# A change to a kernel

A Trainium2 kernel in Tile. Each change is traced through the code before it is run; then its result is given, and at the end why.

## The inputs

From the reference program:

~~~python
D_MODEL = 1024
BATCH = 1
SEQ = 256
DEPTH = 2
N_MIXERS = 2
ROPE_THETA = 500000.0
ROT_DIM = 16
Q_BLOCK = 128
NORM_EPS = 1e-6
NEG_INF = -1e30
DA_HEAD_DIM = 64
DA_V_DIM = 2 * DA_HEAD_DIM
DA_HEADS = D_MODEL // DA_V_DIM
NSA_HEAD_DIM = 64
NSA_HEADS = D_MODEL // NSA_HEAD_DIM
NSA_KV_GROUPS = 2
NSA_HEADS_PER_GROUP = NSA_HEADS // NSA_KV_GROUPS
NSA_CMP_BLOCK = 32
NSA_CMP_STRIDE = 16
NSA_CMP_HIDDEN = 4 * NSA_HEAD_DIM
NSA_SEL_BLOCK = 64
NSA_TOP_N = 16
NSA_WINDOW = 512
NSA_FORCE = 1e4
NSA_IN_DIM = NSA_HEADS * NSA_HEAD_DIM + 6 * NSA_KV_GROUPS * NSA_HEAD_DIM + 3 * NSA_HEADS
MOE_GROUPS = 4
MOE_EXPERTS_PER_GROUP = 8
MOE_EXPERTS = MOE_GROUPS * MOE_EXPERTS_PER_GROUP
MOE_TOP_K = 2
MOE_HIDDEN = D_MODEL // 4
N_MEM = 256
MLSTM_HEADS = 4
MLSTM_HEAD_DIM = D_MODEL // 16
MLSTM_WIDTH = MLSTM_HEADS * MLSTM_HEAD_DIM
MLSTM_CHUNK = 64
MLSTM_CONV = 4
CONF_CHANNELS = D_MODEL // 4
CONF_KERNEL = 31
FOX_HEADS = 8
FOX_HEAD_DIM = D_MODEL // 16
FOX_BLOCK = 128
def setup_inputs(seed=0):
    out = dict(first_inputs(seed))
    for name, value in second_inputs(seed + 1).items():
        if name != "x":
            out[name + "_2"] = value
    return out
def setup_inputs(seed=0):
    import zlib
    import numpy as np
    out = dict(_drawn_inputs(seed))
    spreads = {}
    factors = {'nsa_cmp_pos': 4.171,
     'nsa_cmp_b1': 8.0,
     'moe_b_group': 4.867,
     'moe_b_expert': 2.715,
     'mlstm_conv_b_2': 3.1,
     'mlstm_b_i_2': 64.0,
     'conf_ln_w_2': 3.873,
     'conf_ln_b_2': 2.941,
     'norm_xattn_w_2': 4.175,
     'norm_mem_w_2': 3.564,
     'norm_final_w_2': 8.416,
     'norm_ffn_w_2': 3.726}
    for name, (base, spread) in spreads.items():
        noise = np.random.default_rng([zlib.crc32(name.encode()), seed]).standard_normal(out[name].shape)
        drawn = base * np.exp(spread * noise) if base else spread * noise
        out[name] = __import__('jax').numpy.asarray(drawn.astype(out[name].dtype))
    for name, factor in factors.items():
        out[name] = (out[name] * factor).astype(out[name].dtype)
    return out
~~~

## The kernel

This version passes the check below. Parts that the changes do not touch are left out, as marked.

~~~python
import math
from contextlib import ExitStack
import concourse.bass as bass
import concourse.tile as tile
from concourse import mybir
from concourse.bass import ds
import concourse._compat as _compat
def _warn_once_fixed(msg, *args, **kwargs):
    kwargs.pop("level", None)
_compat.warn_once_per_call_stack = _warn_once_fixed
_compat.log.warn_once_per_call_stack = _warn_once_fixed
try:
# ... lines 13 to 22 left out
OP = mybir.AluOpType
AX = mybir.AxisListType
PSUM = bass.MemoryType.PSUM
NEG = -1e30
CAP = 64
# ... lines 28 to 62 left out
class Kernel:
# ... lines 64 to 70 left out
        if key is not None and key in self.ready:
# ... lines 72 to 89 left out
    def cols(self, w, c0, n):
        return self.get(8, n, [(None, w.rearrange("(p j) n -> p j n", j=8)[:, :, c0:c0 + n])])
    def rows(self, w, c, n=2):
        return self.get(n, w.shape[1], [(None, w[c * 128:(c + n) * 128, :].rearrange("(j p) n -> p j n", p=128))])
    def pieces(self, specs):
        for key, a, b, srcs, perm in specs:
            src = self.get(a, b, srcs, key=key)
            h = max(1, 1024 // b)
            for i in range(0, a, h):
# ... lines 99 to 103 left out
                if perm:
                    for c in range(2):
                        pv = lambda z: z.rearrange("p j (c h d) -> p j c h d", c=2, h=2)[:, :, c]
                        sv = s.rearrange("p j (h c d) -> p j h c d", c=2, h=2)[:, :, :, c]
                        self.nc.scalar.activation(pv(hi), sv, AF.Copy)
                        eng.tensor_tensor(out=pv(lo), in0=sv, in1=pv(hi).bitcast(F32), op=OP.subtract)
                else:
                    self.nc.scalar.activation(hi, s, AF.Copy)
# ... lines 112 to 114 left out
                    if m:
                        self.nc.gpsimd.tensor_tensor(out=fl[:, h * b - m:], in0=fs[:, h * b - m:],
                                                     in1=fh[:, h * b - m:], op=OP.subtract)
                    if m < h * b:
                        self.nc.vector.tensor_tensor(out=fl[:, :h * b - m], in0=fs[:, :h * b - m],
                                                     in1=fh[:, :h * b - m], op=OP.subtract)
# ... lines 121 to 139 left out
    def cspec(self, key, w, c0, n=256, perm=False):
        return key, 8, n, [(None, w.rearrange("(p j) n -> p j n", j=8)[:, :, c0:c0 + n])], perm
    def rspec(self, key, w, c, n=2):
        return key, n, w.shape[1], [(None, w[c * 128:(c + n) * 128, :].rearrange("(j p) n -> p j n", p=128))], False
    def mm3(self, out, l, r, start, stop):
        mm = self.nc.tensor.matmul
        mm(out, l[0], r[0], start=start, stop=False, skip_group_check=True)
        mm(out, l[0], r[1], start=False, stop=False, skip_group_check=True)
        mm(out, l[1], r[0], start=False, stop=stop, skip_group_check=True)
    def split_act(self, hi, lo, src):
        self.nc.scalar.activation(hi, src, AF.Copy)
        self.nc.vector.tensor_tensor(out=lo, in0=src, in1=hi.bitcast(F32), op=OP.subtract)
    def setup(self):
# ... lines 153 to 184 left out
        V = nc.vector
        self.ident = c.tile([128, 128], F32, name="ident")
        V.tensor_scalar(self.ident, jp, 0.0, None, op0=OP.is_equal)
        self.identb = c.tile([128, 128], BF, name="identb")
        V.tensor_copy(self.identb, self.ident)
        self.cmask = c.tile([128, 128], BF, name="cmask")
        V.tensor_scalar(self.cmask, jp, 0.0, NEG, op0=OP.is_gt, op1=OP.mult)
        self.before = c.tile([128, 128], BF, name="before")
        V.tensor_scalar(self.before, jp, 0.0, None, op0=OP.is_gt)
        self.tri = c.tile([128, 256], F32, name="tri")
        V.memset(self.tri, 1.0)
        V.tensor_scalar(self.tri[:, 0:128], jp, 0.0, None, op0=OP.is_ge)
# ... lines 197 to 231 left out
        V.tensor_copy(self.cb, ca[:, :, None].to_broadcast([128, 8, 32]))
        self.pidx = pidx
    def rope_tables(self, psum, P):
        nc, c, V, A = self.nc, self.const, self.nc.vector, self.A
# ... lines 236 to 250 left out
        V.tensor_scalar(ang, pos, freq, None, op0=OP.mult)
# ... lines 252 to 254 left out
        V.tensor_scalar(n, n, big, None, op0=OP.subtract)
# ... lines 256 to 267 left out
        V.tensor_tensor(out=a2, in0=a2, in1=ang, op=OP.max)
# ... lines 269 to 272 left out
        for o in (0, 64):
            V.tensor_scalar(self.swap[:, o:o + 8], self.ident[:, o + 8:o + 16], -1.0, None, op0=OP.mult)
            V.tensor_copy(self.swap[:, o + 8:o + 16], self.ident[:, o:o + 8])
    def rope(self, dst, src, n, ps):
        nc, V = self.nc, self.nc.vector
        nc.tensor.matmul(ps, self.swap, src, start=True, stop=True)
        cb = self.cosT[:, None, :].to_broadcast([128, n, 256])
        sb = self.sinT[:, None, :].to_broadcast([128, n, 256])
        V.tensor_tensor(out=dst, in0=src, in1=cb, op=OP.mult)
        V.tensor_tensor(out=src, in0=ps, in1=sb, op=OP.mult)
        V.tensor_tensor(out=dst, in0=dst, in1=src, op=OP.add)
    def ada(self, l, s, bcast=None, slack=False):
        nc, V = self.nc, self.nc.vector
# ... lines 286 to 303 left out
        nc.scalar.activation(m, ps, AF.Copy)
# ... lines 305 to 313 left out
        else:
            for b in range(2):
# ... lines 316 to 321 left out
                nc.scalar.activation(bcast[:, b * 512:(b + 1) * 512], ps, AF.Copy)
# ... lines 323 to 327 left out
        V = self.nc.vector
# ... lines 329 to 346 left out
    def diag(self, r, d=None):
        d = d or self.tmp.tile([128, 2, 128], F32, name="diag", tag="diag", bufs=1)
        for t in range(2):
            self.nc.vector.tensor_scalar(d[:, t], self.ident, r[:, t:t + 1], None, op0=OP.mult)
# ... lines 351 to 366 left out
    def scaled_hl(self, hi, lo, ps, scale):
        self.nc.scalar.activation(hi, ps, AF.Copy, scale=scale)
        self.nc.vector.scalar_tensor_tensor(lo, ps, scale, hi.bitcast(F32), op0=OP.mult, op1=OP.subtract)
    def norm_T(self, banks, hl, scale, bias=None, d=None):
        nc, V = self.nc, self.nc.vector
        d = d or self.diag(self.rstd())
        for j in range(8):
# ... lines 374 to 383 left out
            else:
                nc.scalar.activation(z, ps, AF.Identity, scale=sj, bias=bias[:, j:j + 1])
                nc.scalar.activation(hi, z, AF.Copy)
            V.tensor_tensor(out=lo, in0=z, in1=hi.bitcast(F32), op=OP.subtract)
    def norm_f(self, banks, f, r, scale, bias=None):
        nc, V = self.nc, self.nc.vector
# ... lines 390 to 452 left out
        V = self.nc.vector
# ... lines 454 to 467 left out
        nc, V = self.nc, self.nc.vector
        V.tensor_reduce(nmx, ps, axis=AX.X, op=OP.max, negate=True)
# ... lines 470 to 474 left out
    def add_mask(self, s):
        self.nc.tensor.matmul(s[:, 0:384].rearrange("p (b k) -> p b k", k=128)[:, 0::2, :], self.identb,
                              self.cmask[:, None, :].to_broadcast([128, 2, 128]), start=False, stop=True,
                              skip_group_check=True)
    def causal_softmax(self, s, pool, bufs=2):
        nc, V = self.nc, self.nc.vector
# ... lines 481 to 483 left out
        for qt in range(2):
# ... lines 485 to 494 left out
    def transposed(self, ps, pool, a0, a1, bufs=2):
        nc = self.nc
        pt = ps.tile([128, 512], F32, name="pt", tag="pt", bufs=bufs)[:, 0:384].rearrange("p (a b) -> p a b", a=3)
        nc.tensor.transpose(pt[:, 0], a0, self.ident)
        for kt in range(2):
            nc.tensor.transpose(pt[:, 1 + kt], a1[:, kt * 128:(kt + 1) * 128], self.ident)
        aT = pool.tile([128, 3, 128], F32, name="aT", tag="aT", bufs=4)
        nc.scalar.activation(aT, pt, AF.Copy)
        return aT
    def diff(self, g1):
        nc, V, A, tc = self.nc, self.nc.vector, self.A, self.tc
# ... lines 506 to 508 left out
        with ExitStack() as ph:
# ... lines 510 to 520 left out
            with ExitStack() as ph1:
# ... lines 522 to 539 left out
                def raws(p, scale):
                    raw = P1.tile([128, 2, 256], F32, name="raw", tag="raw", bufs=2)
                    nc.scalar.activation(raw, p, AF.Copy, scale=scale)
                    return raw
                def roped(key, raw):
                    d = P1.tile([128, 2, 256], F32, name="qk", tag="qk", bufs=4)
                    self.rope(d, raw, 2, mm())
                    QK[key] = d
                def proj(u):
# ... lines 549 to 559 left out
                    nc.scalar.activation(v, p, AF.Copy)
# ... lines 561 to 563 left out
                def qk(h):
# ... lines 565 to 568 left out
                    for qt in range(2):
                        for cc in range(2):
                            r = slice(64 * cc, 64 * cc + 64)
                            nc.tensor.matmul(s[:, cc, 128 * qt:128 + 256 * qt], q[r, hh, qt * 128:(qt + 1) * 128],
                                             k[r, hh, :128 * (qt + 1)], start=qt == 0, stop=False,
                                             skip_group_check=True)
# ... lines 575 to 582 left out
                def tr(h):
                    aw = S.pop(h)
                    pt = ps.tile([128, 3, 128], F32, name="pt", tag="pt", bufs=1)
                    nc.tensor.transpose(pt[:, 0], aw[0], self.ident)
                    for kt in range(2):
                        nc.tensor.transpose(pt[:, 1 + kt], aw[1][:, kt * 128:(kt + 1) * 128], self.ident)
                    aT = P1.tile([128, 3, 128], F32, name="aT", tag="aT", bufs=2)
                    nc.scalar.activation(aT, pt, AF.Copy)
# ... lines 591 to 601 left out
                def norm(u):
# ... lines 603 to 608 left out
                    o = P.tile([128, 4, 128], F32, name="on", tag="on", bufs=2)
                    V.tensor_tensor(out=o, in0=po, in1=r[:, :, None].to_broadcast([128, 4, 128]), op=OP.mult)
                    on[u] = o
                def post(u, p):
                    for q in range(2):
                        for t in range(2):
                            nc.tensor.transpose(p[:, q, t * 128:(t + 1) * 128], on[u][:, 2 * q + t], self.ident)
# ... lines 616 to 626 left out
                V.tensor_tensor(out=nlam, in0=ls[:, 1:2], in1=ls[:, 0:1], op=OP.subtract)
                V.tensor_scalar(nlam, nlam, lam_init, None, op0=OP.subtract)
# ... lines 629 to 677 left out
    def route_prep(self, n, scale, shift, pb):
        V = self.nc.vector
        if shift is not None:
            for j in range(8):
                self.nc.tensor.matmul(pb[:, 0:n], shift[:, j:j + 1].to_broadcast([128, 128]), self.rw[:, j, 0:n],
# ... lines 683 to 685 left out
        V.tensor_tensor(out=rw, in0=rw, in1=scale[:, :, None].to_broadcast([128, 8, n]), op=OP.mult)
    def route_rows(self, n, xT, banks, pl, fill=None):
        self.pl = pl.rearrange("p (t n) -> p t n", t=2)
        def after(t):
# ... lines 690 to 692 left out
            for g in range(2):
                for j in range(4):
                    self.nc.tensor.transpose(pts[g][:, j], self.x[:, t, 4 * g + j::8], self.ident)
            for g in range(2):
                if t and g == 0:
                    self.nc.vector.tensor_copy(xT[:, t, 0:4], pts[g])
                else:
                    self.nc.scalar.activation(xT[:, t, 4 * g:4 * g + 4], pts[g], AF.Copy)
# ... lines 701 to 709 left out
        V, pl = self.nc.vector, self.pl
# ... lines 711 to 724 left out
        V = self.nc.vector
        V.tensor_scalar(self.rsc, self.modT[:, 6 * l + 4], 1.0, None, op0=OP.add)
        V.tensor_tensor(out=self.rsc, in0=self.rsc, in1=self.normT[:, 2 * l + 1], op=OP.mult)
        self.route_prep(36, self.rsc, self.modT[:, 6 * l + 3], pb)
    def rank_slots(self, P, ps, sel, selb, n, between):
        nc, V = self.nc, self.nc.vector
# ... lines 731 to 737 left out
        V.scalar_tensor_tensor(slot, rk, 1.0, sel, op0=OP.add, op1=OP.mult)
# ... lines 739 to 741 left out
        nc, V = self.nc, self.nc.vector
        over = P.tile([128, 2, n], F32, name="over")
        V.tensor_scalar(over, slot, float(cap), None, op0=OP.is_ge)
# ... lines 745 to 750 left out
    def normed_rows(self, P, xnh, xnl, tiles=(0, 1)):
        nc = self.nc
        for t in range(2):
            r = self.rr[:, t:t + 1]
            nc.scalar.activation(xnh[:, t], self.x[:, t], AF.Copy, scale=r)
            if t in tiles:
                xf = P.tile([128, 1024], F32, name="xf", bufs=len(tiles))
                nc.scalar.activation(xf, self.x[:, t], AF.Copy, scale=r)
                nc.gpsimd.tensor_tensor(out=xnl[:, t], in0=xf, in1=xnh[:, t].bitcast(F32), op=OP.subtract)
    def top2(self, P, le, n, iota):
        V = self.nc.vector
# ... lines 762 to 766 left out
        for i in range(2):
# ... lines 768 to 773 left out
            if i == 0:
                V.tensor_tensor(out=d, in0=m8[:, :, 1], in1=m8[:, :, 0], op=OP.subtract)
# ... lines 776 to 778 left out
        self.nc.scalar.activation(P.tile([128, 1], F32, name="warm"), self.zero, AF.Silu)
        return oh, e
    def chosen(self, P, oh, n):
        V = self.nc.vector
        sel = P.tile([128, 2, n], F32, name="sel")
        V.tensor_tensor(out=sel, in0=oh[0], in1=oh[1], op=OP.add)
# ... lines 785 to 788 left out
        V = self.nc.vector
        w0 = P.tile([128, 2], F32, name="w0")
        w1 = P.tile([128, 2], F32, name="w1")
        V.tensor_scalar(w0, e, 1.0, None, op0=OP.add)
# ... lines 793 to 795 left out
        V.tensor_tensor(out=w1, in0=w0, in1=e, op=OP.mult)
# ... lines 797 to 801 left out
    def general(self, ov, n, hT, scale, shift, combo, wg, wu, wd, ff, gate):
        nc, V, tc = self.nc, self.nc.vector, self.tc
        nch = ff // 256
        with ExitStack() as ph:
# ... lines 806 to 808 left out
            with tc.If(flag > 0):
                self.norm_f(self.banks(ps, *[("gT", 1)] * 8), hT, self.rr, scale, shift)
                with tc.For_i(0, n, 1) as e:
                    fe = nc.values_load(ov[0:1, ds(e, 1)], min_val=0, max_val=1)
                    with tc.If(fe > 0):
                        acc = [[ps.tile([128, 512], F32, name=f"gacc{t}{h}") for h in range(2)] for t in range(2)]
                        for c in range(nch):
                            pt = ps.tile([128, 2, 256], F32, name="gpt")
                            for t in range(2):
# ... lines 818 to 829 left out
                                for q in range(2):
                                    nc.tensor.transpose(pt[:, q, t * 128:(t + 1) * 128], sg[:, q::2], self.ident)
                            aT = P.tile([128, 2, 256], F32, name="gaT")
                            nc.scalar.activation(aT, pt, AF.Copy)
# ... lines 834 to 858 left out
    def moe(self, l, g2, more, mid=None, late=None):
        nc, V, A, tc = self.nc, self.nc.vector, self.A, self.tc
        wg, wu, wd = A["moe_w_gate"][l], A["moe_w_up"][l], A["moe_w_down"][l]
        with ExitStack() as ph:
# ... lines 863 to 872 left out
            def onehot(o):
                t_ = PO.tile([128, 2, 4, CAP], F32R, name="oho", tag="oho", bufs=2)
                for t in range(2):
                    V.tensor_tensor(out=t_[:, t], in0=self.iota[:, None, 0:CAP].to_broadcast([128, 4, CAP]),
                                    in1=slot[:, t, 4 * o:4 * o + 4, None].to_broadcast([128, 4, CAP]), op=OP.is_equal)
# ... lines 878 to 892 left out
            def prep(p, pt):
                o, q = divmod(p, 2)
                oh = OHS[o][:, :, q * 128:(q + 1) * 128].bitcast(F32)
                for t in range(2):
                    nc.tensor.transpose(pt[:, t * 128:(t + 1) * 128], oh[:, t], self.ident)
# ... lines 898 to 953 left out
            def gate_up(p):
# ... lines 955 to 957 left out
                for i, nm in enumerate("gu"):
                    for j in range(8):
                        for ex in range(2):
                            c0 = (2 * q + ex) * CAP
                            nc.tensor.matmul(pgu[64 * ex:64 * ex + 64, i], HT[o][:, j, c0:c0 + CAP],
# ... lines 963 to 969 left out
            def tr(p):
                sg = AT[p]
                pt = ps.tile([128, 2, 256], F32, name="pat", tag="y0")
                for q in range(2):
                    nc.tensor.transpose(pt[:, q, 0:128], sg[:, q::2], self.ident)
                aT = P.tile([128, 2, 128], F32, name="aT", tag="maT", bufs=2)
                nc.scalar.activation(aT, pt[:, :, 0:128], AF.Copy)
                AT[p] = aT
            YY = {}
            def down(p):
# ... lines 980 to 990 left out
                for h in range(2):
                    nc.scalar.activation(yh[:, h], y[h], AF.Copy)
                    V.tensor_tensor(out=yl[:, h], in0=y[h], in1=yh[:, h].bitcast(F32), op=OP.subtract)
# ... lines 994 to 1035 left out
    def nsa(self, g1, more_ctx, more):
        nc, V, A, ada = self.nc, self.nc.vector, self.A, self.ada_fill
        w_in, w_out = A["nsa_w_in"][0], A["nsa_w_out"][0]
        w_in3 = w_in.rearrange("(p j) n -> p j n", j=8)
        def two(key, c0, c1, perm=False):
            return key, 8, 256, [(lambda z: z[:, :, 0:128], w_in3[:, :, c0:c0 + 128]),
# ... lines 1042 to 1048 left out
        with ExitStack() as ph:
# ... lines 1050 to 1076 left out
            def raws(p, scale=1.0):
                raw = P1.tile([128, 2, 256], F32, name="raw", tag="raw")
                nc.scalar.activation(raw, p, AF.Copy, scale=scale)
                return raw
            def roped(d, raw):
                self.rope(d, raw, 2, mm())
            def proj(i):
                p = mm()
                yield from self.features(("q", i), p, hT)
                raw = raws(p, 0.125)
                yield
                d = P1.tile([128, 2, 256], F32, name="q", tag="q", bufs=3)
                roped(d, raw)
# ... lines 1090 to 1093 left out
            def cmp_attn(B):
                for g in range(2):
# ... lines 1096 to 1104 left out
                    V.tensor_tensor(out=pcx, in0=sv[:, :, 0], in1=cm[:, :, None, :].to_broadcast([128, 2, 4, 32]),
# ... lines 1106 to 1108 left out
                    V.tensor_tensor(out=pcf, in0=pcf, in1=mx[:, :, None].to_broadcast([128, 8, 32]), op=OP.subtract)
# ... lines 1110 to 1115 left out
                    V.tensor_tensor(out=m4, in0=m4, in1=rv[:, :, None].to_broadcast([128, 2, 4]), op=OP.mult)
                    V.tensor_tensor(out=pcf, in0=pcf, in1=mx[:, :, None].to_broadcast([128, 8, 32]), op=OP.mult)
                    PC[B, g] = pcx
                    yield
                for g in range(2):
                    pt = mm()
                    for t in range(2):
                        nc.tensor.transpose(pt[:, 0, t * 128:(t + 1) * 128],
                                            PC[B, g][:, t].rearrange("p c n -> p (c n)"), self.ident)
                    pcT = P1.tile([128, 256], F32, name="pcT", tag=f"pcT{g}", bufs=1)
                    nc.scalar.activation(pcT, pt[:, 0], AF.Copy)
                    PC[B, g] = pcT
                    yield
            with ExitStack() as pa:
# ... lines 1130 to 1135 left out
                nc.scalar.activation(kcv, p, AF.Copy)
                idr = PA.tile([128, 2, 2, 64], F32, name="idr")
                for r in range(2):
                    V.tensor_copy(idr[:, :, r], self.ident.rearrange("p (g d) -> p g d", g=2))
                sel = PA.tile([128, 2, 32], F32, name="sel")
                i4 = self.ident.rearrange("p (v h q) -> p v h q", v=2, h=2)
                V.tensor_tensor(out=sel, in0=i4[:, :, 0], in1=i4[:, :, 1], op=OP.add)
                blk = PA.tile([128, 4], F32, name="blk")
                V.tensor_reduce(blk, self.ident.rearrange("p (c n) -> p c n", n=32), axis=AX.X, op=OP.add)
                p = mm()
                nc.tensor.transpose(p[:, 0, 0:32], posr, self.ident[0:32, 0:32])
# ... lines 1147 to 1152 left out
                for v in range(2):
# ... lines 1154 to 1157 left out
                    for i in range(2):
                        ab[v, i] = PA.tile([128, 8, 34], F32, name=f"ab{v}{i}")
                        V.memset(ab[v, i][:, :, 32:34], 0.0)
                        for par in range(2):
                            r = slice(64 * par, 64 * par + 64)
                            src = pr[r].rearrange("p g (m r q) -> p r (g m) q", q=2, r=8)[:, :, :, par]
                            V.tensor_tensor(out=ab[v, i][r, :, 0:32], in0=src,
                                            in1=posT[r, v, i, :, None].to_broadcast([64, 8, 32]), op=OP.add)
                drain(ks)
                raw = raws(p)
# ... lines 1168 to 1170 left out
                roped(ksw, raw)
                drain(vs)
                nc.scalar.activation(vsw, p, AF.Copy)
# ... lines 1174 to 1187 left out
                nc.scalar.activation(part, hid, AF.Copy)
# ... lines 1189 to 1199 left out
                nc.scalar.activation(gr, pg[:, 0], AF.Copy)
# ... lines 1201 to 1208 left out
                for i, tb in enumerate((self.cosT, self.sinT)):
                    for t in range(2):
                        nc.tensor.transpose(p[:, t, 8 * i:8 * i + 8], tb[0:8, t * 128:(t + 1) * 128],
                                            self.ident[0:8, 0:8])
# ... lines 1213 to 1215 left out
                co = cs[:, :, 0, None, :].to_broadcast([128, 2, 4, 8])
                si = cs[:, :, 1, None, :].to_broadcast([128, 2, 4, 8])
# ... lines 1218 to 1220 left out
                V.tensor_tensor(out=a1, in0=r4[0], in1=r4[1], op=OP.subtract)
                V.tensor_tensor(out=a2, in0=r4[2], in1=r4[3], op=OP.add)
                p = ps.tile([128, 2, 256], F32, name="pgt", tag="pt", bufs=2)
                for t in range(2):
                    nc.tensor.transpose(p[:, t, 0:128], gr[:, t * 128:(t + 1) * 128], self.ident)
# ... lines 1226 to 1228 left out
                for ch in range(2):
                    nc.tensor.transpose(pt[:, 0, ch * 64:ch * 64 + 64], hs[:, ch * 128:(ch + 1) * 128],
                                        self.ident[0:64, 0:64])
# ... lines 1232 to 1237 left out
                for ch in range(2):
                    V.tensor_copy(hv[:, ch, :, :, 0:16], pv_[:, ch, 1, :, None, :].to_broadcast([128, 2, 4, 16]))
# ... lines 1240 to 1253 left out
                for g in range(2):
                    V.tensor_tensor(out=vb[:, g], in0=pc[:, g, None, 0:64].to_broadcast([128, 4, 64]),
                                    in1=blk[:, :, None].to_broadcast([128, 4, 64]), op=OP.mult)
# ... lines 1257 to 1260 left out
            def qk(n):
# ... lines 1262 to 1264 left out
                for qt in range(2):
                    for g in range(2):
                        r = slice(64 * g, 64 * g + 64)
                        nc.tensor.matmul(s[:, g, 128 * qt:128 + 256 * qt], Q[c][r, qt * 128:(qt + 1) * 128],
                                         ksw[r, i, :128 * (qt + 1)], start=qt == 0, stop=False, skip_group_check=True)
# ... lines 1270 to 1348 left out
    def mem_prep(self, l, bank):
        nc, V = self.nc, self.nc.vector
        m, d = self.memd
        for i in range(4):
# ... lines 1353 to 1357 left out
            for q in range(2):
# ... lines 1359 to 1361 left out
                else:
                    nc.scalar.activation(self.mT[:, j], pt[:, q], AF.Copy, scale=self.nmemT[:, l, j:j + 1])
            yield
    def mem_kv(self, l, c, bank):
# ... lines 1366 to 1378 left out
        if c < 2:
            nc.scalar.activation(self.mk[:, 2 * c:2 * c + 2], p, AF.Copy)
        else:
            nc.scalar.activation(self.mv[:, :, (c - 2) * 256:(c - 1) * 256], p, AF.Copy)
        yield
    def xattn(self, l):
        nc, V, A = self.nc, self.nc.vector, self.A
        w_q, w_o = A["xattn_w_q_2"][l], A["xattn_w_o_2"][l]
        with ExitStack() as ph:
# ... lines 1388 to 1403 left out
            def proj(u):
# ... lines 1405 to 1407 left out
                nc.scalar.activation(q, p, AF.Copy)
# ... lines 1409 to 1424 left out
            def tr(h):
                p = S.pop(h)
                pt = ps.tile([128, 2, 256], F32, name="pt", tag="pt", bufs=2)
                for mt in range(2):
                    for qt in range(2):
                        nc.tensor.transpose(pt[:, mt, qt * 128:(qt + 1) * 128], p[:, qt, mt * 128:(mt + 1) * 128],
                                            self.ident)
                AT[h] = P.tile([128, 2, 256], F32, name="pT")
                nc.scalar.activation(AT[h], pt, AF.Copy)
# ... lines 1434 to 1441 left out
            fill = Filler(proj(0), proj(1), *([self.mem_prep(1, lambda: mm().rearrange("p a b -> p (a b)"))]
                                              if l == 0 else []))
            for n in range(6):
                if n < 4:
                    fill.need(lambda: n in Q)
                    att(n)
                fill.step(1 + n // 2)
                if n >= 2:
                    pv(n - 2)
                fill.step(n // 2)
                if 1 <= n <= 4:
                    tr(n - 1)
                if n == 4:
                    acc = [[mm().rearrange("p a b -> p (a b)") for _ in range(2)],
                           [ps.tile([128, 512], F32, name="acc", tag="s", bufs=2) for _ in range(2)]]
                    o = self.out_proj("o", 4, oT, acc)
                if n >= 4:
                    next(o)
            drain(o)
            if l == 0:
                kv = self.mem_kv(1, 0, lambda: next(self.banks(ps, ("pt", 2))))
                for _ in range(4):
                    next(kv)
                self.add_x(acc)
                drain(kv)
                return
            self.route_prep(8, self.nffnT[:, 1], None, None)
            xT = P.tile([128, 2, 8, 128], F32, name="xT", bufs=1)
            bk = self.banks(ps, ("pt", 2), ("pt", 2), ("mm", 3), ("mm", 3))
            pl = ps.tile([128, 512], F32, name="pl", tag="po", bufs=1)
            self.add_x(acc, after=self.route_rows(8, xT, bk, pl))
            self.route_logits(8, xT, False)
            self.prime()
            for z in self.moe2_specs()[2:2 + len(self.slots)]:
                self.ahead(*z[:4])
    def ffn(self):
        nc, V, A = self.nc, self.nc.vector, self.A
        wg, wu, wd = A["ffn_w_gate_2"][0], A["ffn_w_up_2"][0], A["ffn_w_down_2"][0]
        n = wg.shape[1] // 256
        with ExitStack() as ph:
            specs = []
            for i in range(n + 1):
                if i < n:
                    specs += [self.cspec(("g", i), wg, i * 256), self.cspec(("u", i), wu, i * 256)]
                if i:
                    specs.append(self.rspec(("d", i - 1), wd, 2 * (i - 1)))
            self.feed(ph, specs, 4)
            P = self.pool("ffn", 2, ctx=ph)
            hT = (P.tile([128, 8, 256], F32R, name="hTh", bufs=1), P.tile([128, 8, 256], F32R, name="hTl", bufs=1))
            ps = self.pool("ffnps", psum=True, ctx=ph)
            self.norm_T(self.banks(ps, *[(f"acc{t}{h}", 1) for t in range(2) for h in range(2)], *[("gu", 4)] * 4),
                        hT, self.nffnT[:, 0])
            acc = [[ps.tile([128, 512], F32, name=f"acc{t}{h}") for h in range(2)] for t in range(2)]
            AT = {}
            def down(i):
                aT = AT.pop(i)
                w = [self.piece(("d", i))[0] for _ in range(2)]
                for t in range(2):
                    for h in range(2):
                        for q in range(2):
                            self.mm3(acc[t][h], tuple(z[:, q, t * 128:(t + 1) * 128] for z in aT),
                                     tuple(z[:, h * 512:(h + 1) * 512] for z in w[q]), i + q == 0,
                                     i == n - 1 and q == 1)
            for i in range(n):
                pp = []
                for nm in "gu":
                    p = ps.tile([128, 2, 256], F32, name="pgu", tag="gu", bufs=4)
                    drain(self.features((nm, i), p, hT))
                    pp.append(p)
                sg = P.tile([128, 2, 256], F32, name="sg")
                nc.scalar.activation(sg, pp[0], AF.Silu)
                V.tensor_tensor(out=sg, in0=pp[1], in1=sg, op=OP.mult)
                AT[i] = (P.tile([128, 2, 256], F32R, name="ah"), P.tile([128, 2, 256], F32R, name="al"))
                self.split_act(AT[i][0], AT[i][1], sg)
                if i >= 1:
                    down(i - 1)
            down(n - 1)
            kv = self.mem_kv(1, 1, lambda: next(self.banks(ps, ("gu", 4))))
            for _ in range(4):
                next(kv)
# ... lines 1522 to 1531 stand in the diff
                       ("conf_ln_w_2", 2), ("conf_ln_b_2", 2), ("mlstm_norm_w_2", 2)):
            src = A[key][l]
            pat = "(c p) -> c p" if len(src.shape) == 1 else "k (c p) -> (k c) p"
            nc.gpsimd.dma_start(self.mrows[r0:r0 + n], src.rearrange(pat, p=128))
            r0 += n
        for key, n in (("mlstm_b_i_2", 4), ("mlstm_b_f_2", 4), ("fox_b_f_2", 8)):
            b = A[key]
            nc.gpsimd.dma_start(self.mbias[:, c0:c0 + n],
                                bass.AP(tensor=b.tensor, offset=b.offset + l * n, ap=[[0, 128], [1, n]]))
            c0 += n
    def mixer(self, l, first=None):
        nc, V, A = self.nc, self.nc.vector, self.A
        w_in, w_out = A["w_in_2"][l], A["w_out_2"][l]
        w_in3 = w_in.rearrange("(p j) n -> p j n", j=8)
        with ExitStack() as ph:
            specs = [self.cspec(("glu", i), w_in, 1032 + i * 256) for i in (1, 0)]
            specs.append(("gates", 8, 128, [(lambda z: z[:, :, 0:64], w_in3[:, :, 968:1032]),
                                            (lambda z: z[:, :, 64:128], w_in3[:, :, 3024:3088])], False))
            specs += [self.cspec(("qk", i), w_in, i * 256) for i in range(2)]
            specs += [self.cspec(("mvo", i), w_in, 512 + i * 256) for i in range(2)]
            for i in range(2):
                specs += [self.cspec(("fq", i, k), w_in, 1544 + 512 * k + 256 * i) for k in range(2)]
                specs.append(self.cspec(("fv", i), w_in, 2568 + 256 * i))
            specs += [self.rspec(("o", c // 2), w_out, c) for c in range(0, 8, 2)]
            if l:
                self.feed(ph, specs, 4)
            ps = self.pool("mixps", psum=True, ctx=ph)
            P = self.pool("mix", ctx=ph)
            cat = self.alloc_hl(P, [128, 8, 256], "cat")
            hT = self.alloc_hl(P, [128, 8, 256], "hT")
            cv = P.tile([128, 90], F32, name="cv")
            rows, bias = self.mrows, self.mbias
            def mm():
                return ps.tile([128, 2, 256], F32, name="mm", tag="mm", bufs=3)
            def bank():
                return mm().rearrange("p a b -> p (a b)")
            def scores():
                return ps.tile([128, 2, 512], F32, name="s", tag="s", bufs=1)
            def col(base, stride=1):
# ... lines 1571 to 1577 stand in the diff
            mvo, fv = (g.rearrange("p (t n) -> p t n", t=2) for g in self.gb)
            u = P.tile([128, 2, 286], F32, name="u")
            hc = P.tile([128, 2, 256], F32, name="hc")
            num = P.tile([128, 2, 4, 64], F32, name="num")
            den = P.tile([128, 2, 4], F32, name="den")
            D = set()
            if l == 0:
                for _ in self.banks(ps, ("pt", 2), ("pt", 2), ("s", 1)):
                    pass
                drain(self.mem_prep(0, bank))
                first()
                kv = self.mem_kv(0, 0, bank)
                for _ in range(4):
                    next(kv)
                self.feed(ph, specs, 4)
            bk = self.banks(ps, *[("pt", 2)] * 2, ("po", 1), ("s", 1), *[("mm", 3)] * 2, *[("pt", 2)] * 2)
            self.norm_T(bk, hT, self.nmixT[:, l])
            if l == 0:
                drain(kv)
            def glu():
                V.memset(u[:, :, 0:30], 0.0)
                for i in (1, 0):
                    p = mm()
                    yield from self.features(("glu", i), p, hT)
                    if i == 1:
                        nc.scalar.activation(u[:, :, 30:286], p, AF.Sigmoid)
                        yield
                V.tensor_tensor(out=u[:, :, 30:286], in0=p, in1=u[:, :, 30:286], op=OP.mult)
            def conv_glu():
                for q in range(2):
                    V.tensor_scalar(hc[:, q], u[:, q, 0:256], ccw(q, 0), ccb(q), op0=OP.mult, op1=OP.add)
                for k in range(1, 31):
                    for q in range(2):
                        V.scalar_tensor_tensor(hc[:, q], u[:, q, k:k + 256], ccw(q, k), hc[:, q], op0=OP.mult,
                                               op1=OP.add)
# ... lines 1613 to 1620 stand in the diff
                p = mm()
                for t in range(2):
                    nc.tensor.transpose(p[:, t, 0:128], gT[:, t * 128:(t + 1) * 128], self.ident)
                G = P.tile([128, 2, 16], F32, name="G")
                for i in range(2):
# ... lines 1626 to 1651 stand in the diff
                nc.tensor.matmul(pc[:, 1, 0:4], self.tri[:, 0:128], nl[:, 1, 0:4], start=False, stop=True)
                nM = P.tile([128, 2, 4], F32, name="nM")
                V.tensor_copy(eM, pc[:, :, 0:4])
                yield
                for a in range(2):
                    s = scores()
                    for i in range(2):
                        self.add_u(s[:, i], 2 * a + i, True)
                        self.add_mask(s[:, i])
                    for qt in range(2):
                        sq = s[:, :, 128 * qt:128 + 256 * qt]
                        m = nM[:, qt, 2 * a:2 * a + 2]
                        V.tensor_reduce(m, sq, axis=AX.X, op=OP.max)
                        V.tensor_scalar(m, m, 0.0, -1.0, op0=OP.max, op1=OP.mult)
                        for i in range(2):
                            nc.scalar.activation(Wm[:, 2 * a + i, 128 * qt:128 + 256 * qt], sq[:, i], AF.Exp,
                                                 bias=m[:, i:i + 1])
                    yield
                V.tensor_tensor(out=eM, in0=eM, in1=nM, op=OP.add)
                nc.scalar.activation(eM, eM, AF.Exp)
            def conv_qk():
                for i in range(2):
                    p = mm()
                    yield from self.features(("qk", i), p, hT)
                    for q in range(2):
                        c = 2 * i + q
                        x, y = p[:, q], mqk[:, c]
                        V.tensor_scalar(y, x, mcw(c, 3), mcb(c), op0=OP.mult, op1=OP.add)
                        for k in range(3):
                            d = 3 - k
                            V.scalar_tensor_tensor(y[:, d:], x[:, :256 - d], mcw(c, k), y[:, d:], op0=OP.mult,
                                                   op1=OP.add)
                    yield
                nc.scalar.activation(mqk, mqk, AF.Silu)
            def rows_proj(key, i, dst, act=AF.Copy):
                p = mm()
                yield from self.tokens((key, i), p, hT)
                nc.scalar.activation(dst[:, :, i * 256:(i + 1) * 256], p, act)
                D.add((key, i))
                yield
            FQ, S, AT, PO = {}, {}, {}, {}
            def fox_proj(i):
                for k in range(2):
                    p = mm()
                    yield from self.features(("fq", i, k), p, hT)
                    d = P.tile([128, 2, 256], F32, name="fqk", tag="fqk", bufs=4)
                    nc.scalar.activation(d, p, AF.Copy, scale=1.0 if k else 0.125)
                    FQ[i, k] = d
                    yield
            def qk(n):
                if n < 2:
                    s = scores()
                    for qt in range(2):
                        for i in range(2):
                            r = slice(64 * i, 64 * i + 64)
                            nc.tensor.matmul(s[:, i, 128 * qt:128 + 256 * qt], mqk[r, n, qt * 128:(qt + 1) * 128],
                                             mqk[r, 2 + n, :128 * (qt + 1)], start=True, stop=True)
                    aw = []
                    for i in range(2):
                        w = P.tile([128, 2, 256], F32, name="S", tag="p", bufs=4).rearrange("p a b -> p (a b)")
                        for qt in range(2):
                            z = slice(128 * qt, 128 + 256 * qt)
                            V.scalar_tensor_tensor(w[:, z], s[:, i, z], 0.125, Wm[:, 2 * n + i, z], op0=OP.mult,
                                                   op1=OP.mult, accum_out=den[:, qt, 2 * n + i:2 * n + i + 1])
                        aw.append((w[:, 0:128], w[:, 128:384]))
                    S[n] = aw
                    return
                c = n - 2
                fill.need(lambda: (c // 2, 1) in FQ)
                q, k = FQ[c // 2, 0][:, c % 2], FQ[c // 2, 1][:, c % 2]
                s = scores()
                for qt in range(2):
                    for i in range(2):
                        r = slice(64 * i, 64 * i + 64)
                        nc.tensor.matmul(s[:, i, 128 * qt:128 + 256 * qt], q[r, qt * 128:(qt + 1) * 128],
                                         k[r, :128 * (qt + 1)], start=qt == 0, stop=False, skip_group_check=True)
                for i in range(2):
                    self.add_u(s[:, i], 4 + 2 * c + i, False)
                aw = self.causal_softmax(s, P, 4)
                for qt in range(2):
# ... lines 1732 to 1737 left out
            def pv(n):
                aT = AT.pop(n)
                if n < 2:
# ... lines 1741 to 1746 left out
                    nc.scalar.activation(num[:, :, 2 * n:2 * n + 2], po, AF.Copy)
# ... lines 1748 to 1758 left out
            def mlstm_end():
# ... lines 1760 to 1766 left out
                V.tensor_tensor(out=nv, in0=nv, in1=r[:, :, None].to_broadcast([128, 8, 64]), op=OP.mult)
                sq = P.tile([128, 8, 64], F32, name="msq", tag="raw")
# ... lines 1769 to 1772 left out
                V.tensor_tensor(out=nv, in0=nv, in1=r[:, :, None].to_broadcast([128, 8, 64]), op=OP.mult)
# ... lines 1774 to 1777 left out
                for c in range(2):
                    for t in range(2):
                        nc.tensor.transpose(p[:, c, t * 128:(t + 1) * 128], nr[:, t, c * 128:(c + 1) * 128], self.ident)
# ... lines 1781 to 1783 left out
            def conf_end():
                p = mm()
                for c in range(2):
                    for t in range(2):
                        nc.tensor.transpose(p[:, t, c * 128:(c + 1) * 128], hc[:, c, t * 128:(t + 1) * 128], self.ident)
# ... lines 1789 to 1797 left out
                cr = P.tile([128, 2, 256], F32, name="cr", tag="raw")
                for t in range(2):
                    V.tensor_scalar(cr[:, t], p[:, t], ag[:, t, 0:1], r[:, t:t + 1], op0=OP.subtract, op1=OP.mult)
                yield
                p = mm()
                for c in range(2):
                    for t in range(2):
                        nc.tensor.transpose(p[:, c, t * 128:(t + 1) * 128], cr[:, t, c * 128:(c + 1) * 128], self.ident)
                d = P.tile([128, 2, 256], F32, name="cd", tag="raw")
# ... lines 1807 to 1811 left out
            nc.tensor.transpose(pr[:, 0, 0:90], rows[0:90], self.ident[0:90, 0:90])
# ... lines 1813 to 1817 left out
            fill = Filler(conv_qk(), *[rows_proj("mvo", i, mvo, AF.Sigmoid if i else AF.Copy) for i in range(2)],
# ... lines 1819 to 1858 left out
    def moe2_specs(self):
# ... lines 1860 to 1862 left out
        def down(e, th):
            c0, n = TH[th]
            for k in range(n // 256):
                yield (("d", e, th, k), 2, 1024,
                       [(None, A["moe_w_down_2"][0, e, c0:c0 + n].rearrange("(p j) d -> p j d", j=n // 128)
                         [:, 2 * k:2 * k + 2])], False)
        for i, (e, th) in enumerate(stages):
            c0, n = TH[th]
            for nm, w in (("g", A["moe_w_gate_2"]), ("u", A["moe_w_up_2"])):
                specs += [((nm, e, th, k), 2, n,
                           [(None, w[0, e].rearrange("(p j) n -> p j n", j=8)[:, 2 * k:2 * k + 2, c0:c0 + n])], False)
# ... lines 1874 to 1877 left out
    def moe2(self, temp, gain):
        nc, V, A = self.nc, self.nc.vector, self.A
        wg, wu, wd = A["moe_w_gate_2"][0], A["moe_w_up_2"][0], A["moe_w_down_2"][0]
        TH, stages = self.moe2_stages()
        with ExitStack() as ph:
# ... lines 1883 to 1885 left out
            def onehot(o):
                t_ = PO.tile([128, 2, 2, CAP2], F32R, name="oho", tag="oho", bufs=2)
                for t in range(2):
                    V.tensor_tensor(out=t_[:, t], in0=self.iota[:, None, 0:CAP2].to_broadcast([128, 2, CAP2]),
                                    in1=slot[:, t, 2 * o:2 * o + 2, None].to_broadcast([128, 2, CAP2]),
# ... lines 1891 to 1910 left out
            def prep(e, pt):
                o, q = divmod(e, 2)
                oh = OHS[o][:, :, q * 128:(q + 1) * 128].bitcast(F32)
                for t in range(2):
                    nc.tensor.transpose(pt[:, t * 128:(t + 1) * 128], oh[:, t], self.ident)
# ... lines 1916 to 1923 left out
            with ExitStack() as ph1:
# ... lines 1925 to 1931 left out
                V.scalar_tensor_tensor(xnl[:, 1], self.x[:, 1], self.rr[:, 1:2], xnh[:, 1].bitcast(F32), op0=OP.mult,
                                       op1=OP.subtract)
# ... lines 1934 to 1945 left out
            def gu(e, th, nm, fill):
                c0, n = TH[th]
# ... lines 1948 to 1960 left out
            def act(e, th, pg, pu):
                n = TH[th][1]
                a = P.tile([128, 1024], F32, name="act", tag="act")
                for b in range(2):
# ... lines 1965 to 1967 left out
                    V.scalar_tensor_tensor(ab, pu[:, b, 0:m], ST[e][1], ab, op0=OP.mult, op1=OP.mult)
                AT[e, th] = a
            def tr(e, th):
# ... lines 1971 to 1975 left out
                for j0 in range(0, nj, 4):
                    m = min(4, nj - j0)
                    pt = ps.tile([128, 4, 128], F32, name="pat", tag="misc", bufs=2)
                    for j in range(m):
                        nc.tensor.transpose(pt[:, j], a[:, j0 + j:n:nj], self.ident)
                    hi, lo = aT[0][:, j0:j0 + m], aT[1][:, j0:j0 + m]
                    nc.scalar.activation(hi, pt[:, 0:m], AF.Copy)
                    V.tensor_tensor(out=lo, in0=pt[:, 0:m], in1=hi.bitcast(F32), op=OP.subtract)
# ... lines 1984 to 1986 left out
            def down(e, th):
# ... lines 1988 to 2007 left out
                for h in range(2):
# ... lines 2009 to 2011 left out
                    nc.scalar.activation(hl[0][:, h], yy[h], AF.Copy)
                    V.tensor_tensor(out=hl[1][:, h], in0=yy[h], in1=hl[0][:, h].bitcast(F32), op=OP.subtract)
# ... lines 2014 to 2031 left out
            for i, (e, th) in enumerate(stages):
# ... lines 2033 to 2042 left out
                pu = gu(e, th, "u", fill)
                fill.drain()
                act(e, th, pg, pu)
# ... lines 2046 to 2053 left out
        V = self.nc.vector
# ... lines 2055 to 2058 left out
def program(ctx, tc, A, out):
# ... lines 2060 to 2137 left out
    for t in range(2):
        lo, hi = k.x[:, t, 0:512], k.x[:, t, 512:1024]
        nc.scalar.activation(lo, lo, AF.Copy, scale=r[:, t:t + 1])
# ... lines 2141 to 2168 left out
~~~

## The check

Each version is built for the chip and then run in the instruction-level simulator with its race detector on. The run must end, and the outputs must be finite and agree with the reference within bounds. A version can fail by a data race, a semaphore race, a deadlock, NaN or inf, wrong values, a read of memory that it has not written, or a refusal by the build. The simulator fills memory that was never written with NaN and refuses most reads of bytes that still belong to an earlier tile. Tile gives a tile its slot at its first write; tiles of one tag take their slots in the order in which the code first writes them, while other ready work may be reordered; a deadlock over slots is found when the kernel is built.

## Change 1, to the kernel above

~~~diff
--- before.py
+++ after.py
@@ -1522,10 +1522,8 @@
             self.add_x(acc)
             drain(kv)
     def add_u(self, s, h, start):
-        w = self.ident[:, h:h + 1].to_broadcast([128, 128])
-        for qt in range(2):
-            self.nc.tensor.matmul(s[:, 128 * qt:128 + 256 * qt], w, self.uT[:, :128 * (qt + 1)],
-                                  start=start and qt == 0, stop=False, skip_group_check=True)
+        self.nc.tensor.matmul(s[:, 0:384], self.uw[:, h:h + 1].to_broadcast([128, 128]), self.uT, start=start, stop=False,
+                              skip_group_check=True)
     def mixer_load(self, l):
         nc, A, r0, c0 = self.nc, self.A, 0, 0
         for key, n in (("mlstm_conv_w_2", 16), ("mlstm_conv_b_2", 4), ("conf_conv_w_2", 62), ("conf_conv_b_2", 2),
@@ -1571,7 +1569,9 @@
                 return lambda c, k=0: cv[:, base + stride * k + c:base + stride * k + c + 1]
             mcw, mcb, ccw = col(0, 4), col(16), col(20, 2)
             ccb, lnw, lnb, mnw = col(82), col(84), col(86), col(88)
-            uT = self.uT = P.tile([128, 256], F32, name="uT")
+            uT = self.uT = P.tile([128, 384], F32R, name="uT")
+            uw = self.uw = P.tile([128, 12], F32R, name="uw")
+            V.tensor_tensor(out=uw, in0=self.ident[:, 0:12], in1=self.ident[:, 32:44], op=OP.add)
             eM = P.tile([128, 2, 4], F32, name="eM")
             Wm = P.tile([128, 4, 384], F32, name="Wm")
             mqk = P.tile([128, 4, 256], F32, name="mqk")
@@ -1613,8 +1613,11 @@
                     if k % 2 == 0:
                         yield
             def gates():
+                ni = P.tile([128, 2, 2, 128], F32, name="ni", tag="raw")
+                nw, ip = ni[:, 0], ni[:, 1]
                 p = mm()
                 drain(self.features("gates", p, hT, n=1))
+                V.memset(ni, 0.0)
                 gT = P.tile([128, 256], F32, name="gT")
                 nc.scalar.activation(gT, p[:, 0], AF.Copy)
                 yield
@@ -1626,26 +1629,28 @@
                     V.tensor_tensor(out=G[:, :, 8 * i:8 * i + 8], in0=p[:, :, 56 + 64 * i:64 + 64 * i],
                                     in1=bias[:, None, 8 * i:8 * i + 8].to_broadcast([128, 2, 8]), op=OP.add)
                 f = G[:, :, 4:16]
-                nl = P.tile([128, 2, 12], F32, name="nl")
+                nl = nw[:, :, 0:12]
                 e = P.tile([128, 2, 12], F32, name="ge")
                 V.tensor_scalar(nl, f, -1.0, None, op0=OP.mult)
                 V.tensor_tensor(out=e, in0=nl, in1=f, op=OP.max)
                 nc.scalar.activation(e, e, AF.Exp, scale=-1.0)
                 nc.scalar.activation(e, e, AF.Ln, bias=1.0)
                 V.scalar_tensor_tensor(nl, nl, 0.0, e, op0=OP.max, op1=OP.add)
-                ip = P.tile([128, 2, 12], F32, name="ip")
-                V.memset(ip, 0.0)
-                V.tensor_copy(ip[:, :, 0:4], G[:, :, 0:4])
-                V.memset(uT, 0.0)
+                V.tensor_copy(nw[:, :, 32:44], nl)
+                for i in range(2):
+                    V.tensor_copy(ip[:, :, 32 * i:32 * i + 4], G[:, :, 0:4])
                 yield
                 yield
                 p = mm()
-                pu = p[0:12, 0]
-                nc.tensor.matmul(pu, nl[:, 0], self.tri, start=True, stop=False)
-                nc.tensor.matmul(pu[:, 128:256], nl[:, 1], self.tri[:, 0:128], start=False, stop=False)
+                pu = p[:, 0]
+                nc.tensor.matmul(pu, nw[:, 0], self.tri, start=True, stop=False)
+                nc.tensor.matmul(pu[:, 128:256], nw[:, 1], self.tri[:, 0:128], start=False, stop=False)
                 for t in range(2):
                     nc.tensor.matmul(pu[:, t * 128:(t + 1) * 128], ip[:, t], self.ident, start=False, stop=t == 1)
-                V.tensor_copy(uT[0:12], pu)
+                for c0, n in ((0, 128), (128, 256)):
+                    nc.scalar.activation(uT[:, c0:c0 + n], pu[:, 0:n], AF.Copy)
+                    V.tensor_tensor(out=uT[32:44, c0:c0 + n], in0=pu[32:44, 0:n],
+                                    in1=uT[32:44, c0:c0 + n].bitcast(F32), op=OP.subtract)
                 pc = mm()
                 nc.tensor.matmul(pc[:, 0, 0:4], self.tri[:, 0:128], nl[:, 0, 0:4], start=True, stop=True)
                 nc.tensor.matmul(pc[:, 1, 0:4], self.ones, nl[:, 0, 0:4], start=True, stop=False)
~~~

### Trace

**Step 1. The hunks in order.**
- `add_u`: two fp32 matmuls (stationary `self.ident`, moving `self.uT[:, :128*(qt+1)]`) become one. Its stationary is `self.uw[:, h:h+1]` broadcast to 128 columns, its moving operand the whole `self.uT`, and its output `s[:, 0:384]`.
- Mixer head: `uT` goes from [128, 256] F32 to [128, 384] F32R. A new `uw` [128, 12] F32R is the sum of two 12-column slices of `self.ident`.
- `gates`, top: a new tile `ni` [128, 2, 2, 128] F32, tag `raw`, with views `nw` and `ip`, zeroed by one memset.
- `gates`, middle: `nl` becomes `nw[:, :, 0:12]`; copies go to `nw[:, :, 32:44]` and to `ip` at columns 0 and 32. The tiles `nl` and `ip` and the memset of `uT` are removed.
- `gates`, end: `pu` grows from 12 to 128 partitions. ScalarE fills `uT` in two column ranges, and VectorE rewrites rows 32:44.

**Step 2. Does `uw` select the right rows?** Column h of `self.ident` is one at partition h, and column 32+h at partition 32+h. The sum `self.ident[:, 0:12]` + `self.ident[:, 32:44]` therefore has ones at h and 32+h, for h from 0 to 11. The callers pass `2 * a + i` (0 to 3) and `4 + 2 * c + i` with c = n - 2; the keys `FQ[c // 2, ...]`, with `fox_proj(i)` over two i, give c from 0 to 3, so the largest h is 4 + 6 + 1 = 11. The last column of `uw` is 11, so no slice goes out of bounds. Zeros and ones survive any rounding to F32R exactly. Both inputs are SBUF slices starting at partition 0, so the different-quadrant hazard does not arise.

**Step 3. Does every byte of `uT` get written now that the memset is gone?** The loop runs (c0, n) = (0, 128), then (128, 256). The ScalarE copies write `uT[:, 0:128]` and `uT[:, 128:384]` on all 128 partitions. Together these are the 384 columns of the tile. They read `pu[:, 0:128]` and `pu[:, 0:256]`, with `pu = p[:, 0]`, 256 columns wide.

**Step 4. Is all of `pu` defined?** `nw[:, 0]` is [128, 128], so the first matmul has M = 128 and N = 256, with `start=True`. It writes all 128 partitions of columns 0:256. The next, `nw[:, 1]` into 128:256, adds; `ip[:, t]` into each half adds too. All of `p` is one 2 KiB bank ([2, 256] fp32), and only the first has `start`, so no later clear loses a sum.

**Step 5. Is the stationary defined?** `V.memset(ni, 0.0)` covers both views, 512 columns. Then `nl` fills 0:12, a copy fills 32:44, and the i loop fills `ip` at 0:4 (i = 0) and 32:36 (i = 1). The memset precedes these writes in the code, and Tile tracks the overlap within a tile. Rows 0:12 and 32:44 of `pu` thus hold the same sums; rows 12:32 and 44:128 are zero sums, finite because `tri` and `ident` are finite.

**Step 6. Are the values hi plus lo?** Row h of `uT` becomes hi = rounded `pu`. Row 32+h first becomes the same hi, then `pu[32:44, 0:n]` minus that hi, written in place. The instruction reads and writes the same elements at the same addresses, with no shifted overlap, so each read precedes its own write. Row h plus row 32+h restores u, apart from the rounding of the remainder. The kernel's `split_act` uses the same two-part form, there kept in separate tiles. The product with a one is exact in the stationary. One question is magnitude: `mlstm_b_i_2` is scaled by 64, so u may be large. The residual error is that of a second rounding, far smaller than a single F32R pass would leave.

**Step 7. Are the operands legal?** `in0` is PSUM and `in1` SBUF, so there is only one PSUM tensor input. Both, and the output, start at partition 32, a quadrant boundary, with 12 partitions. The ScalarE and VectorE reads of the same `pu` bank are on different engines; Tile serializes same-bank pairs, and the VectorE step needs ScalarE's hi anyway. The matmul in `add_u` has both operands F32R, each produced by an instruction whose output tile is F32R. Its 384 columns fit one bank, as `s[:, i]` is 512 fp32. The Trainium skill does not say that a zero-step F32R stationary is refused; the old code broadcast an F32 column in the same position.

**Step 8. Do the columns of the scores line up?** The old loop put keys 0:128 at s columns 0:128 (qt = 0) and keys 0:256 at 128:384 (qt = 1). The new `uT` stores u[0:128] then u[0:256] in that layout, so one matmul gives the same map.

**Step 9. Accumulation flags.** For the mLSTM scores, `start=True` now clears and overwrites 0:384 at once; `add_mask` then adds to blocks 0 and 2. For fox, `qk` runs qt = 0 with `start=True`, then qt = 1 onto clear bits, so 0:384 are written and set. `add_u` with `start=False` adds. Heads i = 0 and 1 sit in separate banks of `s`. Both sequences keep their sums, as the PSUM page of the Trainium skill describes the written bits.

**Step 10. Can tag `raw` deadlock?** `ni` takes 2 * 2 * 128 * 4 = 2048 bytes; `msq` (8 * 64 * 4) and `cr` (512 * 4) are 2048 too, so the slot does not grow. The last readers of `ni` are the `pc` matmuls through `nl`. If a later `raw` tile is first written only after those matmuls in code order, the slot is simply handed on. `mlstm_end` consumes `num` and `den`, which need `Wm`, which comes after the `pc` matmuls, so `msq` is later. `conf_end` needs all of `hc`, whose 30 taps yield every second tap, against few yields in `gates`. The lines that order these generators are left out, so this closes only on the printed counts.

**Step 11. Space.** `uT` adds 512 bytes and `uw` 48; `nl` and `ip` give back 96 each. Growth is some hundreds of bytes, and the total cannot be formed from the print.

**Step 12. Weighing.** No step found a fault. The riskiest new access is the read of all 128 rows of `uT`; `nc.scalar.activation(uT[:, c0:c0 + n], pu[:, 0:n], AF.Copy)` closes it, with `V.memset(ni, 0.0)` behind it. What remains open is the unseen order around `raw` and the unseen space total. The forecast is a pass.

Verdict before the run: it passes the check (chance of passing: 87 in 100).

### Result

The version passed the check.

## Why change 1 passed

A near version failed with a data race:

~~~text
PsumBankConflict: PSUM bank conflict (core 0): PE WRITE(s_9319) and the earlier PE WRITE(s_9319) both use PSUM bank 3, partitions 0-31, and nothing orders them: the earlier instruction is PE instruction #4970 and engine PE is only synchronized with PE instructions through #4864. PSUM collision: two Tensor Engine matmuls from different row tiles (stationary operands at SBUF partitions 64 and 0, tiling mode 64x128) write the same PSUM bank quadrant (partitions 0-127 and 0-127) without ordering. The PE array runs different row tiles of one tiling mode concurrently; on trn2 this is NRT error 1004 (PSUM_COLLISION) at 4 or more fp32 columns per matmul and silently wrong sums at 1-2 columns.
[cut]
~~~

From that version to this one:

~~~diff
--- before.py
+++ after.py
@@ -1523,5 +1523,5 @@
             drain(kv)
     def add_u(self, s, h, start):
-        self.nc.tensor.matmul(s[:, 0:384], self.uw[:, h:h + 1].to_broadcast([44, 128]), self.uT, start=start, stop=False,
+        self.nc.tensor.matmul(s[:, 0:384], self.uw[:, h:h + 1].to_broadcast([128, 128]), self.uT, start=start, stop=False,
                               skip_group_check=True)
     def mixer_load(self, l):
@@ -1570,7 +1570,7 @@
             mcw, mcb, ccw = col(0, 4), col(16), col(20, 2)
             ccb, lnw, lnb, mnw = col(82), col(84), col(86), col(88)
-            uT = self.uT = P.tile([44, 384], F32R, name="uT")
-            uw = self.uw = P.tile([44, 12], F32R, name="uw")
-            V.tensor_tensor(out=uw, in0=self.ident[0:44, 0:12], in1=self.ident[0:44, 32:44], op=OP.add)
+            uT = self.uT = P.tile([128, 384], F32R, name="uT")
+            uw = self.uw = P.tile([128, 12], F32R, name="uw")
+            V.tensor_tensor(out=uw, in0=self.ident[:, 0:12], in1=self.ident[:, 32:44], op=OP.add)
             eM = P.tile([128, 2, 4], F32, name="eM")
             Wm = P.tile([128, 4, 384], F32, name="Wm")
@@ -1614,10 +1614,9 @@
                         yield
             def gates():
-                nw = P.tile([128, 2, 44], F32, name="nl")
-                ip = P.tile([128, 2, 44], F32, name="ip")
+                ni = P.tile([128, 2, 2, 128], F32, name="ni", tag="raw")
+                nw, ip = ni[:, 0], ni[:, 1]
                 p = mm()
                 drain(self.features("gates", p, hT, n=1))
-                V.memset(nw, 0.0)
-                V.memset(ip, 0.0)
+                V.memset(ni, 0.0)
                 gT = P.tile([128, 256], F32, name="gT")
                 nc.scalar.activation(gT, p[:, 0], AF.Copy)
@@ -1644,5 +1643,5 @@
                 yield
                 p = mm()
-                pu = p[0:44, 0]
+                pu = p[:, 0]
                 nc.tensor.matmul(pu, nw[:, 0], self.tri, start=True, stop=False)
                 nc.tensor.matmul(pu[:, 128:256], nw[:, 1], self.tri[:, 0:128], start=False, stop=False)
~~~

The easiest place to break it is PSUM bank sharing between row tiles in the fox `qk`. For i = 1, `q[r, ...]` with `r = slice(64 * i, 64 * i + 64)` has its stationary operand at partitions 64 to 127 and writes `s[:, 1]`. `self.add_u(s[:, i], 4 + 2 * c + i, False)` then adds into the same bank.

In the near version `self.uw[:, h:h + 1].to_broadcast([44, 128])` contracts over 44 partitions from 0. The message reports stationary operands at partitions 64 and 0 in mode 64x128, both writing `s`, with nothing ordering them. The likely pair is that score matmul and `add_u`.

The rule is in the message and on the PSUM and TensorE pages of the Trainium skill: row tiles of one tiling mode run concurrently and may not write one bank quadrant unordered.

Here `to_broadcast([128, 128])` makes `add_u` span all 128 rows, so it is no 64-row tile beside the score matmul. The kernel before the change was protected the same way, by `self.ident[:, h:h + 1]` over 128 partitions.

The full span needs 128 defined rows of `uT`: `V.memset(ni, 0.0)`, the 128-column `nw` and `ip`, and `pu = p[:, 0]` supply zeros outside 0:12 and 32:44.

The trace in hindsight. The forecast was right, but the trace never raised the row-tile question, the fault its near version shows. Step 9 judged the scores by written bits and banks alone and did not compare the partitions of `q[r, ...]` with those of `uw`. Steps 3 to 5 correctly closed the other half, that all 128 rows of `uT` are defined.

False: step 10 says "all of `hc`, whose 30 taps"; there are 31, tap 0 in the first `V.tensor_scalar` and 30 in the loop.

Step 10 also rested on left-out ordering lines, and step 11 on an unseen total. The pass settles, for this build and simulator, the `raw` slot, the space and the F32R broadcast; a chip run is not run.

To carry over. When a matmul accumulates into a bank that 64-row matmuls also write, compare the partition spans of the stationary operands: a span trimmed to 44 rows became a row tile of their mode, while the full 128 rows passed.
